# A change to a kernel

A Trainium2 kernel in Tile. Each change is traced through the code before it is run; then its result is given, and at the end why.

## The inputs

From the reference program:

~~~python
D_MODEL = 1024
BATCH = 1
SEQ = 2048
DEPTH = 1
HEAD_DIM = 64
DIL_PAIRS = ((128, 1), (512, 4), (2048, 16))
DIL_HEADS_PER_GROUP = 4
DIL_HEADS = DIL_HEADS_PER_GROUP * len(DIL_PAIRS)
DIL_WIDTH = DIL_HEADS * HEAD_DIM
DIL_OUT_WIDTH = DIL_HEADS_PER_GROUP * HEAD_DIM
SWA_WINDOW = 128
SWA_Q_HEADS = 8
SWA_KV_HEADS = 2
SWA_Q_WIDTH = SWA_Q_HEADS * HEAD_DIM
SWA_KV_WIDTH = SWA_KV_HEADS * HEAD_DIM
ROPE_THETA = 500000.0
ROPE_DIM = HEAD_DIM // 4
D_FF = 4 * D_MODEL
BLOCK = 128
EPS = 1e-6
NEG = -1e30
IN_SIZES = (DIL_WIDTH, DIL_WIDTH, DIL_WIDTH, SWA_Q_WIDTH, SWA_KV_WIDTH, SWA_KV_WIDTH, D_MODEL, D_MODEL)
IN_WIDTH = sum(IN_SIZES)
kernel_name = "hybrid_dilated_swa_sink_gated_block"
_drawn_inputs = setup_inputs
def setup_inputs(seed: int = 0) -> dict:
    key = jax.random.key(seed)
    ks = jax.random.split(key, 16)
    f32 = jnp.float32
    def w(k, shape, fan_in):
        return jax.random.normal(k, shape, f32) * (fan_in ** -0.5)
    def gain(k, shape):
        return 1.0 + 0.02 * jax.random.normal(k, shape, f32)
    x = jax.random.normal(ks[0], (BATCH, SEQ, D_MODEL), f32)
    offset = jax.random.randint(ks[1], (BATCH, 1), 0, 1024, dtype=jnp.int32)
    positions = (offset + jnp.arange(SEQ, dtype=jnp.int32)[None, :]).astype(jnp.int32)
    return {
        "x": x,
        "positions": positions,
        "ln1_g": gain(ks[2], (DEPTH, D_MODEL)),
        "w_in": w(ks[3], (DEPTH, D_MODEL, IN_WIDTH), D_MODEL),
        "q_norm_a": gain(ks[4], (DEPTH, HEAD_DIM)),
        "k_norm_a": gain(ks[5], (DEPTH, HEAD_DIM)),
        "q_norm_b": gain(ks[6], (DEPTH, HEAD_DIM)),
        "k_norm_b": gain(ks[7], (DEPTH, HEAD_DIM)),
        "sinks": 0.5 * jax.random.normal(ks[8], (DEPTH, SWA_Q_HEADS), f32),
        "w_branch_a": w(ks[9], (DEPTH, DIL_OUT_WIDTH, D_MODEL), DIL_OUT_WIDTH),
        "w_branch_b": w(ks[10], (DEPTH, SWA_Q_WIDTH, D_MODEL), SWA_Q_WIDTH),
        "w_out": w(ks[11], (DEPTH, D_MODEL, D_MODEL), D_MODEL),
        "ln2_g": gain(ks[12], (DEPTH, D_MODEL)),
        "w_up": w(ks[13], (DEPTH, D_MODEL, D_FF), D_MODEL),
        "w_down": w(ks[14], (DEPTH, D_FF, D_MODEL), D_FF),
    }
def setup_inputs(seed=0):
    import zlib
    import numpy as np
    out = dict(_drawn_inputs(seed))
    spreads = {}
    factors = {'ln1_g': 8.0,
     'q_norm_a': 8.0,
     'k_norm_a': 8.0,
     'q_norm_b': 8.0,
     'k_norm_b': 8.0,
     'sinks': 200.0,
     'ln2_g': 9.308}
    for name, (base, spread) in spreads.items():
        noise = np.random.default_rng([zlib.crc32(name.encode()), seed]).standard_normal(out[name].shape)
        drawn = base * np.exp(spread * noise) if base else spread * noise
        out[name] = __import__('jax').numpy.asarray(drawn.astype(out[name].dtype))
    for name, factor in factors.items():
        out[name] = (out[name] * factor).astype(out[name].dtype)
    return out
~~~

## The kernel

This version passes the check below. Parts that the changes do not touch are left out, as marked.

~~~python
import math
import numpy as np
import concourse.bass as bass
import concourse.tile as tile
from concourse import mybir
from concourse.masks import make_identity
F32 = mybir.dt.float32
F32R = mybir.dt.float32r
BF16 = mybir.dt.bfloat16
I32 = mybir.dt.int32
AF = mybir.ActivationFunctionType
ALU = mybir.AluOpType
AX = mybir.AxisListType.X
PSUM = bass.MemoryType.PSUM
DRAM = bass.MemoryType.DRAM
P = 128
D = 1024
S = 2048
KD = D // P
NB = S // P
HD = 64
HALF = 8
DFF = 4096
FC = 256
EPS = 1e-6
NEG = -1e30
QA, KA, VA, QB, KB, GA, GB = 0, 768, 1536, 2304, 2816, 3072, 4096
ROPE_THETA = 500000.0
RIGHT = "right"
def _two_pi_terms(total, bits, n):
    out, rest = [], total
    for _ in range(n - 1):
        e = math.floor(math.log2(abs(rest))) - (bits - 1)
        t = math.floor(rest / 2.0 ** e) * 2.0 ** e
        out.append(t)
        rest -= t
    out.append(float(np.float32(rest)))
    return out
def hybrid_layer(tc, x, positions, ln1_g, w_in, q_norm_a, k_norm_a, q_norm_b, k_norm_b, sinks,
# ... lines 40 to 45 left out
    const = tc.alloc_tile_pool(name="const", bufs=1)
    rawp = tc.alloc_tile_pool(name="rawp", bufs=3)
    wap = tc.alloc_tile_pool(name="wap", bufs=16)
    hTp = tc.alloc_tile_pool(name="hTp", bufs=1)
    edge = tc.alloc_tile_pool(name="edge", bufs=1, side=RIGHT)
    edge.tile([P, 56], F32, name="edge_pad")
    att = tc.alloc_tile_pool(name="att", bufs=1, side=RIGHT)
    few = tc.alloc_tile_pool(name="few", bufs=1, side=RIGHT)
    psp = tc.alloc_tile_pool(name="psp", bufs=8, space=PSUM)
    dram = tc.alloc_tile_pool(name="scratch", bufs=1, space=DRAM)
    def raw(name):
        return rawp.tile([P, D], F32, tag="raw", name=name)
    def bank(name):
        return psp.tile([P, 512], F32, tag="ps", name=name)
    def T(name, dtype=F32):
        return att.tile([P, 512], dtype, tag="T", bufs=11, name=name)
    def split(hi, lo, src, eng=None):
        nc.scalar.copy(hi, src)
        (eng or nc.vector).tensor_tensor(lo, src, hi, op=ALU.subtract)
    def mm3(out, lhs, rhs, first, last, more=False):
        nc.tensor.matmul(out, lhs[0], rhs[0], start=first, stop=False, skip_group_check=more)
        nc.tensor.matmul(out, lhs[0], rhs[1], start=False, stop=False, skip_group_check=more)
        nc.tensor.matmul(out, lhs[1], rhs[0], start=False, stop=last, skip_group_check=more)
    ident = const.tile([P, P], F32, name="ident")
    make_identity(nc, ident)
    mhalf = const.tile([P, 10], F32, name="mhalf")
    nc.vector.memset(mhalf, -0.5)
    g1T = const.tile([P, KD], F32, name="g1T")
    g2T = const.tile([P, KD], F32, name="g2T")
    sink_b = few.tile([P, 8], F32, name="sink_b")
    nsink_b = few.tile([P, 8], F32, name="nsink_b")
    gains = att.tile([P, 4, HD], F32, name="gains")
    UW = 264
    hT = hTp.tile([P, KD, S], F32, name="hT")
    hT_dram = dram.tile([P, KD, S], F32, name="hT_dram")
    xin = {}
    def load_x(i):
        xin[i] = raw(f"x{i}")
        nc.sync.dma_start(xin[i], x[i * P:(i + 1) * P, :])
    def rms_scale(src, junk, pool, i, tag):
        ss = pool.tile([P, 1], F32, tag="ss", bufs=2, name=f"ss{tag}{i}")
        nc.scalar.activation(junk, src, AF.Square, scale=1.0 / 32.0, accum_out=ss)
        rs = pool.tile([P, 1], F32, tag="rsx", bufs=2, name=f"rsx{tag}{i}")
        nc.gpsimd.tensor_scalar(ss, ss, EPS, None, op0=ALU.add)
        nc.gpsimd.tensor_tensor(rs, ss, mhalf[:, 0:1], op=ALU.pow)
        return rs
    def hpre(i):
        xt = xin[i]
        junk = att.tile([P, D], BF16, tag="T", bufs=11, name=f"junk{i}")
        rs = rms_scale(xt, junk, few, i, "x")
        nc.vector.tensor_scalar(xt, xt, rs, None, op0=ALU.mult)
    def hpost(i):
        xt = xin.pop(i)
        for half in range(2):
            pt = bank(f"hps{i}_{half}")
            ks = slice(4 * half, 4 * half + 4)
            for j in range(4):
                k = 4 * half + j
                nc.tensor.transpose(pt[:, j * P:(j + 1) * P], xt[:, k * P:(k + 1) * P], ident)
            nc.vector.tensor_tensor(hT[:, ks, i * P:(i + 1) * P], pt.rearrange("p (j t) -> p j t", j=4),
                                    g1T[:, ks].unsqueeze(2).broadcast_to([P, 4, P]), op=ALU.mult)
        nc.sync.dma_start(hT_dram[:, :, i * P:(i + 1) * P], hT[:, :, i * P:(i + 1) * P])
    group_w, group_r = {}, {}
    def wa_tiles(g, k):
        group_w[g, k] = [wap.tile([P, 768], F32R, tag="wa", name=f"wa{e}{g}_{k}") for e in "hl"]
        return group_w[g, k]
    def um_raw(name):
        return few.tile([P, 3, UW], F32, tag="um", bufs=2, name=name).rearrange("p a b -> p (a b)")[:, 0:768]
    def load_group_w(g, k, r=None):
        if r is None:
            r = um_raw(f"rw{g}_{k}") if k in (3, 4) else raw(f"rw{g}_{k}")[:, 0:768]
        group_r[g, k] = r
        if g == 3:
            nc.sync.dma_start(r, w_in[k * P:(k + 1) * P, QB:QB + 768])
        else:
            src = w_in[k * P:(k + 1) * P, 0:3 * 768].rearrange("p (a c) -> p a c", a=3)
            nc.sync.dma_start(r.rearrange("p (a c) -> p a c", a=3), src[:, :, 256 * g:256 * g + 256])
    def split_group_w(g, k):
        hi, lo = wa_tiles(g, k)
        split(hi, lo, group_r.pop((g, k)), nc.gpsimd if k in (1, 4) else nc.vector)
    def load_first_w(k):
        rows = slice(k * P, (k + 1) * P)
        if k in (3, 4, 5, 6):
            load_group_w(0, k, um_raw(f"rw0_{k}") if k > 4 else raw(f"rw0_{k}")[:, 0:768])
            group_r[0, k] = [(group_r[0, k], slice(0, 768))]
            return
        r1, r2 = T(f"rw0a{k}"), T(f"rw0b{k}")[:, 0:256]
        nc.sync.dma_start(r1.rearrange("p (a c) -> p a c", a=2),
                          w_in[rows, 0:2 * 768].rearrange("p (a c) -> p a c", a=2)[:, :, 0:256])
        nc.sync.dma_start(r2, w_in[rows, VA:VA + 256])
        group_r[0, k] = [(r1, slice(0, 512)), (r2, slice(512, 768))]
    def split_first_w(k):
        hi, lo = wa_tiles(0, k)
        for r, cols in group_r.pop((0, k)):
            split(hi[:, cols], lo[:, cols], r, nc.gpsimd if k in (4, 6) else nc.vector)
    masks = att.tile([P, 2, 3, P], F32, name="masks")
    def make_masks():
        nc.gpsimd.memset(masks, 0.0)
        for j, cmp in enumerate((ALU.is_ge, ALU.is_gt)):
            for e in (0, 2):
                nc.gpsimd.affine_select(out=masks[:, j, e, :], in_=masks[:, j, e, :], compare_op=cmp, fill=NEG,
                                        base=0, pattern=[[1, P]], channel_multiplier=-1)
            nc.gpsimd.affine_select(out=masks[:, j, 1, :], in_=masks[:, j, 1, :], compare_op=ALU.is_ge, fill=NEG,
                                    base=0, pattern=[[-1, P]], channel_multiplier=1)
    cs = att.tile([P, 2, 3, NB, HALF], F32, name="cs")
    pos_rows = T("pos_rows", I32)[0:NB, 0:P]
    pos_i = few.tile([P, 2, NB], I32, name="pos_i")
    posf = few.tile([P, 3, NB], F32, name="posf")
    def rope_positions():
        rowf = T("rowf")[0:NB, 0:P]
        nc.vector.tensor_copy(rowf, pos_rows)
        pp = bank("posps")
        nc.tensor.transpose(pp[:, 0:NB], rowf, ident[0:NB, 0:NB])
        nc.vector.tensor_copy(posf[:, 0, :], pp[:, 0:NB])
        nc.vector.tensor_copy(posf[:, 1, :].rearrange("p (r b) -> p b r", b=4),
                              pos_i[:, 0, :].rearrange("p (b r) -> p b r", r=4))
        nc.vector.tensor_copy(posf[:, 2, :], pos_i[:, 1, :])
    def rope_tables(ls):
        inv_freq = np.float32(ROPE_THETA) ** (-np.arange(0, 16, 2, dtype=np.float32) / np.float32(16))
        nl = ls.stop - ls.start
        size = nl * NB * HALF
        flat, nf = T(f"rope{nl}")[:, 0:size], T(f"ropen{nl}")[:, 0:size]
        ang = flat.rearrange("p (n i) -> p n i", i=HALF)
        for i in range(HALF):
            nc.vector.tensor_scalar(ang[:, :, i], posf[:, ls, :].rearrange("p l n -> p (l n)"), float(inv_freq[i]),
                                    None, op0=ALU.mult)
        ni = T(f"ropei{nl}", I32)[:, 0:size]
        for mult in (8192, 1):
            period = 2.0 * math.pi * mult
            nc.vector.tensor_scalar(nf, flat, 1.0 / period, None, op0=ALU.mult)
            nc.vector.tensor_copy(ni, nf)
            nc.vector.tensor_copy(nf, ni)
            for t in _two_pi_terms(period, 7, 5):
                nc.vector.scalar_tensor_tensor(flat, nf, -t, flat, op0=ALU.mult, op1=ALU.add)
        nc.vector.tensor_scalar(flat, flat, 3.1415925, -3.1415925, op0=ALU.min, op1=ALU.max)
        nc.scalar.activation(cs[:, 1, ls].rearrange("p l n i -> p (l n i)"), flat, AF.Sin)
        nc.vector.tensor_scalar(nf, flat, -1.0, None, op0=ALU.mult)
        nc.vector.tensor_tensor(nf, nf, flat, op=ALU.max)
        nc.vector.tensor_scalar(nf, nf, -1.0, math.pi / 2, op0=ALU.mult, op1=ALU.add)
        nc.scalar.activation(cs[:, 0, ls].rearrange("p l n i -> p (l n i)"), nf, AF.Sin)
    blocks = [(g, n) for g in range(4) for n in range(NB)]
    NBL = len(blocks)
    st = [{} for _ in blocks]
    u_dram = [dram.tile([S, UW], F32, name=f"u_dram{g}") for g in range(3)]
    o_dram = dram.tile([P, 6, S], F32, name="o_dram")
    ring = att.tile([P, 3, 12, P], F32R, name="ring")
    def toks(g, n):
        if g == 1:
            return (n // 4) + 4 * P * (n % 4), 4
        if g == 2:
            return n, 16
        return n * P, 1
    def has_prev(t):
        g, n = blocks[t]
        return {0: n > 0, 1: n % 4 > 0, 2: False, 3: n > 0}[g]
    def key_blocks(t):
        if not has_prev(t):
            return [0]
        return [0, 1] if t % 3 == 0 else [1, 0]
    def a_split(t):
        g, n = blocks[t]
        t0, step = toks(g, n)
        src = hT[:, :, bass.ds(t0, P, step=step)]
        hs = st[t]["hs"] = []
        for q in range(2):
            pair = [att.tile([P, 4, P], F32R, tag="hs", bufs=6, name=f"hs{e}{t}_{q}") for e in "hl"]
            split(pair[0], pair[1], src[:, 4 * q:4 * q + 4, :], nc.gpsimd if q or g == 3 else nc.vector)
            hs += [[p[:, k, :] for p in pair] for k in range(4)]
    def a_project(t):
        g, n = blocks[t]
        s = st[t]
        hs = s.pop("hs")
        psA, psB = s["ps"] = bank(f"psA{g}_{n}"), bank(f"psB{g}_{n}")
        for k in range(KD):
            w = group_w[g, k]
            mm3(psA, hs[k], [w_[:, 0:512] for w_ in w], k == 0, k == KD - 1)
            mm3(psB[:, 0:256], hs[k], [w_[:, 512:768] for w_ in w], k == 0, k == KD - 1)
    def a_stats(t):
# ... lines 224 to 228 left out
        ss = few.tile([P, 10], F32, tag="hss", bufs=2, name=f"hss{t}")
        rs = s["rs"] = few.tile([P, 10], F32, tag="hrs", bufs=2, name=f"hrs{t}")
        nv = 128 if g == 3 else 256
        v = s["v"] = att.tile([P, 256], F32, tag="v", bufs=6, name=f"v{t}")
        nc.scalar.activation(sq.rearrange("p h d -> p (h d)"), psA, AF.Square, scale=0.125)
        nc.vector.tensor_reduce(ss[:, 0:8], sq, axis=AX, op=ALU.add)
        if g == 3:
            sqk = few.tile([P, 2, HD], F32, tag="t2", bufs=1, name=f"sqk{t}")
            nc.scalar.activation(sqk.rearrange("p h d -> p (h d)"), psB[:, 0:P], AF.Square, scale=0.125)
            nc.vector.tensor_reduce(ss[:, 8:10], sqk, axis=AX, op=ALU.add)
        nc.gpsimd.tensor_scalar(ss[:, 0:nh], ss[:, 0:nh], EPS, None, op0=ALU.add)
        nc.gpsimd.tensor_tensor(rs[:, 0:nh], ss[:, 0:nh], mhalf[:, 0:nh], op=ALU.pow)
        nc.scalar.copy(v[:, 0:nv], psB[:, 256 - nv:256])
    def a_norm(t):
        g, n = blocks[t]
        s = st[t]
        psA, psB = s.pop("ps")
        rs = s.pop("rs")
        qn = s["qn"] = att.tile([P, 10, HD], F32, tag="qn", bufs=2, name=f"qn{t}")
        if g == 3:
            nc.vector.tensor_tensor(qn[:, 0:8, :].rearrange("p (j e) d -> p e j d", e=2),
                                    psA.rearrange("p (e j d) -> p e j d", e=2, d=HD),
                                    rs[:, 0:8].rearrange("p (e j) -> p e j", e=2).unsqueeze(3)
                                    .broadcast_to([P, 2, 4, HD]), op=ALU.mult)
            nc.vector.tensor_tensor(qn[:, 8:10, :], psB[:, 0:P].rearrange("p (h d) -> p h d", d=HD),
                                    rs[:, 8:10].unsqueeze(2).broadcast_to([P, 2, HD]), op=ALU.mult)
            nh = 10
            for hs, j in ((slice(0, 8), 2), (slice(8, 10), 3)):
                nc.gpsimd.tensor_tensor(qn[:, hs, :], qn[:, hs, :],
                                        gains[:, j:j + 1, :].broadcast_to([P, hs.stop - hs.start, HD]), op=ALU.mult)
        else:
            nh = 8
            nc.vector.tensor_tensor(qn[:, 0:8, :], psA.rearrange("p (h d) -> p h d", d=HD),
                                    rs[:, 0:8].unsqueeze(2).broadcast_to([P, 8, HD]), op=ALU.mult)
            q4 = qn[:, 0:8, :].rearrange("p (a h) d -> p a h d", a=2)
            nc.gpsimd.tensor_tensor(q4, q4, gains[:, 0:2, :].unsqueeze(2).broadcast_to([P, 2, 4, HD]), op=ALU.mult)
        l = g % 3
        t1 = few.tile([P, 10, 16], F32, tag="t1", bufs=1, name=f"t1{t}")
        t2 = few.tile([P, 10, 16], F32, tag="t2", bufs=1, name=f"t2{t}")
        cos = cs[:, 0, l, n:n + 1, :].unsqueeze(2).broadcast_to([P, nh, 2, HALF])
        sin = cs[:, 1, l, n:n + 1, :].unsqueeze(2).broadcast_to([P, nh, 2, HALF])
        rot = qn[:, 0:nh, 0:16].rearrange("p h (e i) -> p h e i", e=2)
        nc.gpsimd.tensor_tensor(t2[:, 0:nh, :].rearrange("p h (e i) -> p h e i", e=2), rot, sin, op=ALU.mult)
        nc.gpsimd.tensor_tensor(t1[:, 0:nh, :].rearrange("p h (e i) -> p h e i", e=2), rot, cos, op=ALU.mult)
        nc.gpsimd.tensor_tensor(qn[:, 0:nh, 0:8], t1[:, 0:nh, 0:8], t2[:, 0:nh, 8:16], op=ALU.subtract)
# ... lines 274 to 291 left out
        for src, ea, eb in parts:
# ... lines 293 to 298 left out
    def c_scores(t):
# ... lines 300 to 312 left out
        mx = few.tile([P, 8], F32, tag="mx", bufs=2, name=f"mx{t}")
        if g == 3:
            nm = few.tile([P, 8], F32, tag="nm", bufs=2, name=f"nm{t}")
            den = few.tile([P, 8], F32, tag="den3", bufs=2, name=f"den{t}")
        else:
            s["u"] = few.tile([P, UW], F32, tag="UT", bufs=4, name=f"ut{t}")
# ... lines 319 to 347 left out
        if g == 3:
            es = few.tile([P, 8], F32, tag="es", bufs=2, name=f"es{t}")
# ... lines 350 to 413 left out
        t0, step = toks(g, n)
# ... lines 415 to 420 left out
    def merge_load(i):
        u = merging[i] = few.tile([P, 3, UW], F32, tag="um", bufs=2, name=f"um{i}")
        for g in range(3):
            nc.sync.dma_start(u[:, g, :], u_dram[g][i * P:(i + 1) * P, :])
    def merge_weigh(i):
        u = merging[i]
        nm, den = u[:, :, 256:260], u[:, :, 260:264]
        mm = few.tile([P, 4], F32, tag="mm", bufs=2, name=f"mm{i}")
        e = few.tile([P, 3, 4], F32, tag="me", bufs=2, name=f"me{i}")
# ... lines 430 to 443 left out
    def merge_out(i):
        u = merging.pop(i)
        pm = bank(f"pm{i}")
        for j in range(2):
            nc.tensor.transpose(pm[:, j * P:(j + 1) * P], u[:, 0, j * P:(j + 1) * P], ident)
        oT = T(f"mT{i}")[:, 0:256]
        nc.scalar.copy(oT, pm[:, 0:256])
        nc.sync.dma_start(o_dram[:, 0:2, i * P:(i + 1) * P], oT.rearrange("p (j t) -> p j t", j=2))
# ... lines 452 to 467 left out
    for j in (0, 2):
        nc.gpsimd.tensor_scalar(gains[:, j, :], gains[:, j, :], 0.125, None, op0=ALU.mult)
    nc.sync.dma_start(sink_b, sinks[0:1, :].broadcast_to([P, 8]))
    nc.gpsimd.tensor_scalar(nsink_b, sink_b, -1.0, None, op0=ALU.mult)
    nc.sync.dma_start(g2T, ln2_g[0].rearrange("(k p) -> p k", p=P), allow_slow_non_contiguous=True)
    for k in range(KD):
# ... lines 474 to 478 left out
    mix_dram = dram.tile([P, KD, S], F32, name="mix_dram")
# ... lines 480 to 484 left out
    def A4(name):
        return pools["A"].tile([P, D], F32R, tag="A", bufs=10, name=name)
    def B4(name, dtype=F32R):
        return pools["B"].tile([P, D], dtype, tag="B", bufs=19, name=name)
    def tmp(name, dtype=F32, shape=(P, 512)):
        return pools["A"].tile(list(shape), dtype, tag="tmp", bufs=4, name=name)
    def wslot(name):
        return pools["w"].tile([P, D], F32R, tag="w", bufs=16, name=name)
    def split_raw(name, r, n=D, eng=None):
        hi, lo = wslot(name + "h"), wslot(name + "l")
        split(hi[:, 0:n], lo[:, 0:n], r[:, 0:n], eng)
        return hi, lo
    def halves(name, src, c0, alloc, eng=None):
        r = raw(name + "r")
        nc.sync.dma_start(r.rearrange("p (k t) -> p k t", k=2), src[:, :, c0:c0 + 512])
        hi, lo = alloc(name + "h"), alloc(name + "l")
        split(hi, lo, r, eng)
        return [(hi[:, e * 512:(e + 1) * 512], lo[:, e * 512:(e + 1) * 512]) for e in range(2)]
    def load_hs(c, k2):
        alloc = A4 if c % 2 == 0 or k2 == 0 else B4
        hs_.setdefault(c, []).extend(halves(f"hs{c}_{k2}", hT_dram[:, 2 * k2:2 * k2 + 2, :], 512 * c, alloc))
    def load_os(c, i2):
        os_.setdefault(c, []).extend(halves(f"os{c}_{i2}", o_dram[:, 2 * i2:2 * i2 + 2, :], 512 * c, B4))
    def gate_weights(hf, m):
        cols = slice(m * P, (m + 1) * P)
        res = gw[hf, m] = []
        for a, c0 in enumerate((GA, GB)):
            r = raw(f"rg{hf}_{m}_{a}")
            nc.sync.dma_start(r.rearrange("p (k n) -> p k n", k=KD), w_src[:, :, c0 + m * P:c0 + (m + 1) * P])
            w = split_raw(f"wg{hf}_{m}_{a}", r, eng=nc.gpsimd if a else nc.vector)
            res.append([[w_[:, k * P:(k + 1) * P] for w_ in w] for k in range(KD)])
        r = raw(f"rb{hf}_{m}")
        rv = r[:, 0:6 * P].rearrange("p (i n) -> p i n", i=6)
        nc.sync.dma_start(rv[:, 0:2, :], wa_src[:, :, cols])
        for e in range(2):
            nc.sync.dma_start(rv[e * HD:(e + 1) * HD, 2:6, :], wb_src[e][:, :, cols])
        w = split_raw(f"wb{hf}_{m}", r, 6 * P, eng=nc.gpsimd)
        res.append([[w_[:, i * P:(i + 1) * P] for w_ in w] for i in range(6)])
    def gate_unit(m, c, a):
        pg = bank(f"pg{m}_{c}_{a}")
        w = gw[c // 2, m][a]
        for k in range(KD):
            mm3(pg, w[k], hs_[c][k], k == 0, k == KD - 1)
        sg = gate[m, c, a] = tmp(f"sig{m}_{c}_{a}")
        nc.scalar.activation(sg, pg, AF.Sigmoid)
    def branch_unit(m, c):
        w = gw[c // 2, m][2]
        for a, js in ((0, (0, 1)), (1, (2, 3, 4, 5))):
            pb = bank(f"pb{m}_{c}_{a}")
            for j in js:
                mm3(pb, w[j], os_[c][j], j == js[0], j == js[-1])
            nc.vector.tensor_tensor(gate[m, c, a], gate[m, c, a], pb, op=ALU.mult)
        nc.vector.tensor_tensor(gate[m, c, 0], gate[m, c, 0], gate[m, c, 1], op=ALU.add)
        nc.sync.dma_start(mix_dram[:, m, 512 * c:512 * c + 512], gate[m, c, 0])
    for t in range(NBL + 5):
        if 0 < t < NBL - 1:
            a_split(t + 1)
        if t < NBL:
            a_project(t)
            g, n = blocks[t]
            if n == NB - 1 and g < 3:
                for k in range(KD):
                    split_group_w(g + 1, k)
# ... lines 548 to 552 left out
            a_stats(t)
            if n == NB - 2 and g < 3:
                for k in range(5):
                    load_group_w(g + 1, k)
        if t == NBL:
            hTp.release()
            wap.release()
            pools["w"] = tc.alloc_tile_pool(name="wp", bufs=16)
            pools["A"] = tc.alloc_tile_pool(name="ga", bufs=1)
            for k2 in range(4):
                load_hs(0, k2)
            gate_weights(0, 0)
        if t + 2 < NB:
            hpost(t + 2)
        if 0 <= t - 1 < NBL and t != NBL:
            b_transpose(t - 1)
        if 0 <= t - 2 < NBL:
# ... lines 570 to 580 left out
        if 0 <= t - 5 < NBL:
            f_outputs(t - 5)
        if t + 3 < NB:
            load_x(t + 3)
            hpre(t + 3)
        m = t - (3 * NB + 5)
        if 0 <= m < NB:
            merge_weigh(m)
            merge_out(m)
        if 0 <= m + 1 < NB:
            merge_load(m + 1)
        if t >= NBL + 1:
# ... lines 593 to 598 left out
    pools["B"] = tc.alloc_tile_pool(name="gb", bufs=1, side=RIGHT)
# ... lines 600 to 611 left out
    gate_weights(0, 2)
    order = [(0, m) for m in range(2, 8)] + [(1, m) for m in range(8)]
    for i, (hf, m) in enumerate(order):
        for c in (2 * hf, 2 * hf + 1):
            for a in range(2):
                gate_unit(m, c, a)
            branch_unit(m, c)
            if c % 2 == 0 and i + 1 < len(order):
                gate_weights(*order[i + 1])
            if hf == 0 and m == 7:
                for k2 in range(4):
                    load_hs(c + 2, k2)
                for i2 in range(3):
                    load_os(c + 2, i2)
    PRODUCTS = (("A11", "B11"), ("S1", "T1"), ("S2", "T2"), ("S4", "B22"), ("S3", "T3"), ("A12", "B21"),
                ("A22", "T4"))
    A_NAMES, B_NAMES = [p[0] for p in PRODUCTS], [p[1] for p in PRODUCTS]
    BANKS = (0, 1, 0, 1, 0, 2, 0)
    HN = 1024
    x2_dram = dram.tile([S, D], F32, name="x2_dram")
    b_dram = [{n: dram.tile([P, 4, 512], F32, name=f"b_dram{hf}_{n}") for n in B_NAMES} for hf in range(2)]
    pools["B"].release()
    pools["A"].release()
    poolT1 = tc.alloc_tile_pool(name="mT1", bufs=1, side=RIGHT, reuse_waits="tile")
    poolS = tc.alloc_tile_pool(name="mS", bufs=1, side=RIGHT, reuse_waits="tile")
    poolO = tc.alloc_tile_pool(name="oO", bufs=1, reuse_waits="tile")
    x2, hn, hb = {}, {}, {}
    def O4(name, tag, bufs, dtype=F32R):
        return poolO.tile([P, D], dtype, tag=tag, bufs=bufs, name=name)
    def norm2_pre(i):
        xt = x2[i]
        junk = O4(f"junky{i}", "junk", 1, BF16)
        rs = rms_scale(xt, junk, poolO, i, "y")
        hn[i] = O4(f"hn{i}", "hn", 2, F32)
        nc.vector.tensor_scalar(hn[i], xt, rs, None, op0=ALU.mult)
    def norm2_post(i):
        hf, c, j = i // 8, i // 4 % 2, i % 4
        xt = hn.pop(i)
        cols = slice(j * P, (j + 1) * P)
        def keep(n, t):
            nc.sync.dma_start(b_dram[hf][n][:, :, cols], t)
        for half in range(2):
            pt = bank(f"h2ps{i}_{half}")
            for q in range(4):
                k = 4 * half + q
                nc.tensor.transpose(pt[:, q * P:(q + 1) * P], xt[:, k * P:(k + 1) * P], ident)
            ks = slice(4 * half, 4 * half + 4)
            t2 = hb[half, c] = poolO.tile([P, 4, P], F32, tag="hb", bufs=6, name=f"hb{i}_{half}")
            nc.vector.tensor_tensor(t2, pt.rearrange("p (j t) -> p j t", j=4),
                                    g2T[:, ks].unsqueeze(2).broadcast_to([P, 4, P]), op=ALU.mult)
        if c == 0:
            keep("B11", hb[0, 0])
            keep("B21", hb[1, 0])
            return
        keep("B22", hb[1, 1])
        def summed(n, a, b):
            t = poolO.tile([P, 4, P], F32, tag="hsum", bufs=3, name=f"hsum{n}_{i}")
            nc.gpsimd.tensor_tensor(t, a, b, op=ALU.subtract)
            keep(n, t)
            return t
        t1 = summed("T1", hb[0, 1], hb[0, 0])
        t2 = summed("T2", hb[1, 1], t1)
        summed("T3", hb[1, 1], hb[0, 1])
        summed("T4", hb[1, 0], t2)
    def load_mix(i):
        r = raw(f"rmix{i}")
        nc.sync.dma_start(r.rearrange("p (k t) -> p k t", k=KD), mix_dram[:, :, i * P:(i + 1) * P])
        mx = O4(f"mh{i}", "mx", 4), O4(f"ml{i}", "mx", 4)
        split(mx[0], mx[1], r)
        x2[i] = O4(f"x2_{i}", "x2", 2, F32)
        nc.sync.dma_start(x2[i], x[i * P:(i + 1) * P, :])
        return mx
    Bops = [{}, {}]
    def token_operand(hf, o):
        n = B_NAMES[o]
        pool = poolT1 if (o < 4 if hf == 0 else 2 <= o < 6) else pools["T2"]
        bufs = 8 if pool is poolT1 else 10
        t = Bops[hf][n] = [pool.tile([P, 4, 512], F32R, tag="t", bufs=bufs, name=f"{n}{e}{hf}") for e in "hl"]
        for q in range(2):
            r = raw(f"rb{hf}_{n}_{q}")
            ks = slice(2 * q, 2 * q + 2)
            rv = r.rearrange("p (k t) -> p k t", k=2)
            nc.sync.dma_start(rv, b_dram[hf][n][:, ks, :])
            split(t[0][:, ks, :], t[1][:, ks, :], rv, nc.gpsimd if q else nc.vector)
    up_src = w_up.rearrange("(h k p) n -> h p k n", p=P, h=2)
    NF = DFF // FC
    def up_operands(hf, f):
        r = []
        for h in range(2):
            r.append(raw(f"rwu{hf}_{f}_{h}").rearrange("p (k n) -> p k n", k=4))
            nc.sync.dma_start(r[h], up_src[h][:, :, f * FC:(f + 1) * FC])
        a11, a21 = r[0][:, :, 0:P], r[0][:, :, P:2 * P]
        a12, a22 = r[1][:, :, 0:P], r[1][:, :, P:2 * P]
        def summed(n, a, b, op, eng):
            t = poolS.tile([P, 4, P], F32, tag="s", bufs=2, name=f"s{n}_{hf}_{f}")
            eng.tensor_tensor(t, a, b, op=op)
            return t
        res = {}
        def put(n, src):
            res[n] = [poolS.tile([P, 4, P], F32R, tag="S", bufs=12, name=f"{n}{e}_{hf}_{f}") for e in "hl"]
            split(res[n][0], res[n][1], src, nc.gpsimd)
        put("A11", a11)
        s1 = summed("1", a21, a22, ALU.add, nc.gpsimd)
        put("S1", s1)
        s2 = summed("2", s1, a11, ALU.subtract, nc.gpsimd)
        put("S2", s2)
        put("S4", summed("4", a12, s2, ALU.subtract, nc.vector))
        put("S3", summed("3", a11, a21, ALU.subtract, nc.vector))
        put("A12", a12)
        put("A22", a22)
        return res
    wo = []
    for k in range(KD):
        r = raw(f"rwo{k}")
        nc.sync.dma_start(r, w_out[k * P:(k + 1) * P, :])
        wo.append(split_raw(f"wo{k}", r, eng=nc.gpsimd if k % 2 else nc.vector))
    order = [8 * hf + 4 * c + j for hf in range(2) for j in range(4) for c in range(2)]
    mx = load_mix(order[0])
    for n, i in enumerate(order):
        nxt = load_mix(order[n + 1]) if n + 1 < NB else None
        for nh in range(2):
            ns = slice(nh * 512, (nh + 1) * 512)
            po = bank(f"po{i}_{nh}")
            for k in range(KD):
                ks = slice(k * P, (k + 1) * P)
                mm3(po, [t[:, ks] for t in mx], [t[:, ns] for t in wo[k]], k == 0, k == KD - 1)
            nc.vector.tensor_tensor(x2[i][:, ns], x2[i][:, ns], po, op=ALU.add)
        nc.sync.dma_start(x2_dram[i * P:(i + 1) * P, :], x2[i])
        if n > 0:
            norm2_post(order[n - 1])
        norm2_pre(i)
        if 10 <= n < 14:
            token_operand(0, n - 10)
        mx = nxt
    A_next = up_operands(0, 0)
    norm2_post(order[-1])
    poolO.release()
    pools["w"].release()
    pools["T2"] = tc.alloc_tile_pool(name="mT2", bufs=1, side=RIGHT, reuse_waits="tile")
    poolU = tc.alloc_tile_pool(name="mU", bufs=1, reuse_waits="tile")
    poolF = tc.alloc_tile_pool(name="mF", bufs=1, reuse_waits="tile")
    u_ops_dram = [[dram.tile([P, 7, 4, 2, P], F32, name=f"u2_dram{hf}_{F}") for F in range(NF // 2)] for hf in range(2)]
    def Ft(name):
        return poolF.tile([P, 512], F32, tag="f", bufs=3, name=name)
    def up_products(hf, f, A, B, then):
        u = poolU.tile([P, 7, 512], F32, tag="u", bufs=2, name=f"u_{hf}_{f}")
        a11, a21, a12, a22 = u[:, 0, :], Ft(f"a21_{hf}_{f}"), u[:, 5, :], u[:, 6, :]
        ps = [bank(f"p{n}{hf}_{f}") for n in "abc"]
        def relu2(t, src=None):
            nc.scalar.activation(t, t if src is None else src, AF.Relu)
            nc.scalar.activation(t, t, AF.Square)
        for i, (a, b) in enumerate(PRODUCTS):
            p, more = ps[BANKS[i]], i not in (0, 1, 5)
            for k in range(4):
                mm3(p, [t[:, k, :] for t in A[a]], [t[:, k, :] for t in B[b]], k == 0 and not more, k == 3, more)
            if i == 0:
                nc.scalar.copy(a11, p)
            elif i == 1:
                nc.scalar.copy(a22, p)
            elif i == 2:
                nc.scalar.copy(a21, p)
            elif i == 3:
                nc.vector.tensor_tensor(a21, a21, p, op=ALU.add)
                relu2(a21)
            elif i == 4:
                nc.vector.tensor_tensor(a22, a22, p, op=ALU.add)
                relu2(a22)
                nc.vector.tensor_tensor(u[:, 1, :], a21, a22, op=ALU.add)
            elif i == 5:
                nc.vector.tensor_tensor(a11, a11, p, op=ALU.add)
                relu2(a11)
                nc.vector.tensor_tensor(u[:, 2, :], u[:, 1, :], a11, op=ALU.subtract)
                nc.vector.tensor_tensor(u[:, 4, :], a11, a21, op=ALU.subtract)
            else:
                relu2(a12, p)
                nc.vector.tensor_tensor(u[:, 3, :], a12, u[:, 2, :], op=ALU.subtract)
            then(i)
        nc.sync.dma_start(u_ops_dram[hf][f // 2][:, :, :, f % 2, :], u.rearrange("p o (j t) -> p o j t", j=4))
    Wops = {}
    def down_operands(F, ns, fs, quarter, temp):
        ts = {}
        for n in B_NAMES:
            for f in fs:
                b = [[quarter(f, m, n_) for n_ in range(2)] for m in range(2)]
                if n[0] == "B":
                    src = b[int(n[1]) - 1][int(n[2]) - 1]
                else:
                    x_, y_ = {"T1": (b[0][1], b[0][0]), "T2": (b[1][1], ts.get(f)), "T3": (b[1][1], b[0][1]),
                              "T4": (b[1][0], ts.get(f))}[n]
                    if n in ("T3", "T4") and n not in ns:
                        continue
                    src = ts[f] if n in ("T2", "T4") else temp(n, f)
                    nc.vector.tensor_tensor(src, x_, y_, op=ALU.subtract)
                    if n == "T1":
                        ts[f] = src
                if n in ns:
                    if (F, n) not in Wops:
                        Wops[F, n] = pools["T2"].tile([P, 2, 2, 512], F32R, tag="t", bufs=10, name=f"w{n}_{F}")
                    t = Wops[F, n]
                    split(t[:, 0, f, :], t[:, 1, f, :], src, nc.gpsimd)
    def down_rows(F, f, m):
        t0 = (2 * F + f) * FC + m * P
        return slice(t0, t0 + P)
    def first_down_operands():
        for f in range(2):
            r = []
            for m in range(2):
                r.append(raw(f"rwd0_{f}_{m}"))
                nc.sync.dma_start(r[m], w_down[down_rows(0, f, m), :])
            down_operands(0, B_NAMES[0:4], [f], lambda f, m, n: r[m][:, n * 512:(n + 1) * 512],
                          lambda n, f: Ft(f"w{n}s0_{f}"))
    def next_down_operands(F, ns):
        b = {}
        for f in range(2):
            for m in range(2):
                for n in range(2):
                    b[f, m, n] = poolS.tile([P, 512], F32, tag="S", bufs=12, name=f"rwd{F}_{f}_{m}_{n}")
                    nc.sync.dma_start(b[f, m, n], w_down[down_rows(F, f, m), n * 512:(n + 1) * 512])
        down_operands(F, ns, range(2), lambda f, m, n: b[f, m, n],
                      lambda n, f: poolS.tile([P, 512], F32, tag="S" if n == "T1" else "s",
                                              bufs=12 if n == "T1" else 2, name=f"w{n}s{F}_{f}"))
    for hf in range(2):
        if hf == 0:
            for o in range(4, 7):
                token_operand(0, o)
        for f in range(NF):
            A = A_next
            last = f == NF - 1
            def then(i):
                if hf == 0 and last and i < 5:
                    token_operand(1, i + 2)
            up_products(hf, f, A, Bops[hf], then)
            if f + 1 < NF or hf == 0:
                A_next = up_operands(hf + last, 0 if last else f + 1)
            if hf == 0 and f in (NF - 4, NF - 3):
                token_operand(1, f - (NF - 4))
            if hf == 1 and f == NF - 5:
                first_down_operands()
    poolF.release()
    poolU.release()
    poolV = tc.alloc_tile_pool(name="mV", bufs=1, reuse_waits="tile")
    acc = []
    for p in range(8):
        a = poolT1.tile([P, 2, D], F32, tag="t", bufs=8, name=f"acc{p}")
        for c in range(2):
            i = 8 * (p // 4) + 4 * c + p % 4
            nc.sync.dma_start(a[:, c, :], x2_dram[i * P:(i + 1) * P, :])
        acc.append(a)
    GOES = ((0, 0), (1, 1), (0, 1), (0, 1), (1, 1), (0, 0), (1, 0))
    LAST = {3: (0, 1), 4: (1, 1), 5: (0, 0), 6: (1, 0)}
    def u_operand(F, g, o):
        hf, j = g // 2, 2 * (g % 2)
        r = raw(f"ru{F}_{g}_{o}")[:, 0:512]
        nc.sync.dma_start(r.rearrange("p (j f t) -> p j f t", j=2, f=2), u_ops_dram[hf][F][:, o, j:j + 2, :, :])
        t = poolV.tile([P, 2, 512], F32R, tag="v", bufs=9, name=f"uo{F}_{g}_{o}")
        split(t[:, 0, :], t[:, 1, :], r, nc.gpsimd)
        return t.rearrange("p h (j f t) -> p h j f t", j=2, f=2)
    NFF = NF // 2
    for F in range(NFF):
        for g in range(4):
            ps = [[bank(f"pd{F}_{g}_{q}_{b}") for b in range(3)] for q in range(2)]
            for i in range(7):
                U = u_operand(F, g, i)
                if F == 0 and g == 0 and i == 0:
                    next_down_operands(0, B_NAMES[4:7])
                w = Wops[F, B_NAMES[i]]
                first = i in (0, 1, 5)
                for q in range(2):
                    p = ps[q][BANKS[i]]
                    for f in range(2):
                        mm3(p, [U[:, e, q, f, :] for e in range(2)], [w[:, e, f, :] for e in range(2)],
                            f == 0 and first, f == 1, not first)
                for q in range(2):
                    p = ps[q][BANKS[i]]
                    c, n = GOES[i]
                    ns = slice(n * 512, (n + 1) * 512)
                    t = acc[2 * g + q][:, c, ns]
                    nc.vector.tensor_tensor(t, t, p, op=ALU.add)
                    if F == NFF - 1 and i in LAST:
                        pr = 2 * g + q
                        b = 8 * (pr // 4) + 4 * c + pr % 4
                        nc.sync.dma_start(out[b * P:(b + 1) * P, ns], t)
            if g == 1 and F + 1 < NFF:
                next_down_operands(F + 1, B_NAMES)
    for pool in (poolV, pools["T2"], poolS, poolT1, edge, dram, psp, rawp, const):
        pool.release()
_INS = ['x', 'positions', 'ln1_g', 'w_in', 'q_norm_a', 'k_norm_a', 'q_norm_b', 'k_norm_b', 'sinks',
        'w_branch_a', 'w_branch_b', 'w_out', 'ln2_g', 'w_up', 'w_down']
def kernel(**inputs):
# ... lines 901 to 904 left out
    for name in _INS:
        a = np.ascontiguousarray(inputs[name])
        arrays[f"in_{name}_dram"] = a
        args.append(nc.dram_tensor(f"in_{name}_dram", a.shape, mybir.dt.from_np(a.dtype), kind="ExternalInput").ap())
    args.append(nc.dram_tensor("out_0_dram", (1, S, D), F32, kind="ExternalOutput").ap())
# ... lines 910 to 914 left out
~~~

## The check

Each version is built for the chip and then run in the instruction-level simulator with its race detector on. The run must end, and the outputs must be finite and agree with the reference within bounds. A version can fail by a data race, a semaphore race, a deadlock, NaN or inf, wrong values, a read of memory that it has not written, or a refusal by the build. The simulator fills memory that was never written with NaN and refuses most reads of bytes that still belong to an earlier tile. Tile gives a tile its slot at its first write; tiles of one tag take their slots in the order in which the code first writes them, while other ready work may be reordered; a deadlock over slots is found when the kernel is built. The race detector takes semaphore waits and drains, with what follows from them, as order. Queue order serves between TensorE's matmuls and transposes, except in the row-tile case below; on another engine it does not order a compute instruction's write after an earlier compute instruction's read, whatever the distance. It also counts as data races, when nothing orders them, two engines on one PSUM bank and 32-partition quadrant, reads included; two matmuls from different row tiles of one tiling mode into one bank and quadrant; and two Pool instructions in which different Q7 cores both read or both write the same 16 partitions, the cores being counted from each operand's start partition. A wait on an engine's compute instruction covers its earlier compute instructions. Most reads of SBUF or PSUM bytes last written under another tensor's name are refused, padding included.

## Change 1, to the kernel above

~~~diff
--- before.py
+++ after.py
@@ -644,7 +644,7 @@
         rs = rms_scale(xt, junk, poolO, i, "y")
         hn[i] = O4(f"hn{i}", "hn", 2, F32)
         nc.vector.tensor_scalar(hn[i], xt, rs, None, op0=ALU.mult)
-    def norm2_post(i):
+    def norm2_post(i, tile_hb, tile_sum):
         hf, c, j = i // 8, i // 4 % 2, i % 4
         xt = hn.pop(i)
         cols = slice(j * P, (j + 1) * P)
@@ -656,7 +656,7 @@
                 k = 4 * half + q
                 nc.tensor.transpose(pt[:, q * P:(q + 1) * P], xt[:, k * P:(k + 1) * P], ident)
             ks = slice(4 * half, 4 * half + 4)
-            t2 = hb[half, c] = poolO.tile([P, 4, P], F32, tag="hb", bufs=6, name=f"hb{i}_{half}")
+            t2 = hb[half, c] = tile_hb(i, half)
             nc.vector.tensor_tensor(t2, pt.rearrange("p (j t) -> p j t", j=4),
                                     g2T[:, ks].unsqueeze(2).broadcast_to([P, 4, P]), op=ALU.mult)
         if c == 0:
@@ -665,7 +665,7 @@
             return
         keep("B22", hb[1, 1])
         def summed(n, a, b):
-            t = poolO.tile([P, 4, P], F32, tag="hsum", bufs=3, name=f"hsum{n}_{i}")
+            t = tile_sum(n, i)
             nc.gpsimd.tensor_tensor(t, a, b, op=ALU.subtract)
             keep(n, t)
             return t
@@ -673,6 +673,10 @@
         t2 = summed("T2", hb[1, 1], t1)
         summed("T3", hb[1, 1], hb[0, 1])
         summed("T4", hb[1, 0], t2)
+    def hb_tile(i, half):
+        return poolO.tile([P, 4, P], F32, tag="hb", bufs=6, name=f"hb{i}_{half}")
+    def hsum_tile(n, i):
+        return poolO.tile([P, 4, P], F32, tag="hsum", bufs=3, name=f"hsum{n}_{i}")
     def load_mix(i):
         r = raw(f"rmix{i}")
         nc.sync.dma_start(r.rearrange("p (k t) -> p k t", k=KD), mix_dram[:, :, i * P:(i + 1) * P])
@@ -692,7 +696,7 @@
             ks = slice(2 * q, 2 * q + 2)
             rv = r.rearrange("p (k t) -> p k t", k=2)
             nc.sync.dma_start(rv, b_dram[hf][n][:, ks, :])
-            split(t[0][:, ks, :], t[1][:, ks, :], rv, nc.gpsimd if q else nc.vector)
+            split(t[0][:, ks, :], t[1][:, ks, :], rv, nc.gpsimd if q and (hf, o) > (0, 3) else nc.vector)
     up_src = w_up.rearrange("(h k p) n -> h p k n", p=P, h=2)
     NF = DFF // FC
     def up_operands(hf, f):
@@ -737,14 +741,14 @@
                 mm3(po, [t[:, ks] for t in mx], [t[:, ns] for t in wo[k]], k == 0, k == KD - 1)
             nc.vector.tensor_tensor(x2[i][:, ns], x2[i][:, ns], po, op=ALU.add)
         nc.sync.dma_start(x2_dram[i * P:(i + 1) * P, :], x2[i])
-        if n > 0:
-            norm2_post(order[n - 1])
-        norm2_pre(i)
+        if 0 < n < NB - 1:
+            norm2_post(order[n - 1], hb_tile, hsum_tile)
+        if n < NB - 2:
+            norm2_pre(i)
         if 10 <= n < 14:
             token_operand(0, n - 10)
         mx = nxt
     A_next = up_operands(0, 0)
-    norm2_post(order[-1])
     poolO.release()
     pools["w"].release()
     pools["T2"] = tc.alloc_tile_pool(name="mT2", bufs=1, side=RIGHT, reuse_waits="tile")
@@ -753,6 +757,14 @@
     u_ops_dram = [[dram.tile([P, 7, 4, 2, P], F32, name=f"u2_dram{hf}_{F}") for F in range(NF // 2)] for hf in range(2)]
     def Ft(name):
         return poolF.tile([P, 512], F32, tag="f", bufs=3, name=name)
+    def late_norm2(i):
+        xt = hn[i] = raw(f"x2l{i}")
+        nc.sync.dma_start(xt, x2_dram[i * P:(i + 1) * P, :])
+        junk = raw(f"hbl{i}")
+        rs = rms_scale(xt, junk, poolS, i, "z")
+        nc.vector.tensor_scalar(xt, xt, rs, None, op0=ALU.mult)
+        norm2_post(i, lambda i, half: junk[:, half * 512:(half + 1) * 512].rearrange("p (k t) -> p k t", k=4),
+                   lambda n, i: Ft(f"hsl{n}{i}").rearrange("p (k t) -> p k t", k=4))
     def up_products(hf, f, A, B, then):
         u = poolU.tile([P, 7, 512], F32, tag="u", bufs=2, name=f"u_{hf}_{f}")
         a11, a21, a12, a22 = u[:, 0, :], Ft(f"a21_{hf}_{f}"), u[:, 5, :], u[:, 6, :]
@@ -830,6 +842,11 @@
         down_operands(F, ns, range(2), lambda f, m, n: b[f, m, n],
                       lambda n, f: poolS.tile([P, 512], F32, tag="S" if n == "T1" else "s",
                                               bufs=12 if n == "T1" else 2, name=f"w{n}s{F}_{f}"))
+    u_raw = {}
+    def u_load(F, g, o):
+        hf, j = g // 2, 2 * (g % 2)
+        r = u_raw[F, g, o] = raw(f"ru{F}_{g}_{o}")[:, 0:512]
+        nc.sync.dma_start(r.rearrange("p (j f t) -> p j f t", j=2, f=2), u_ops_dram[hf][F][:, o, j:j + 2, :, :])
     for hf in range(2):
         if hf == 0:
             for o in range(4, 7):
@@ -840,9 +857,17 @@
             def then(i):
                 if hf == 0 and last and i < 5:
                     token_operand(1, i + 2)
+            if last and hf == 0:
+                A_next = up_operands(1, 0)
+            if last and hf == 1:
+                for o in range(3):
+                    u_load(0, 0, o)
             up_products(hf, f, A, Bops[hf], then)
-            if f + 1 < NF or hf == 0:
-                A_next = up_operands(hf + last, 0 if last else f + 1)
+            if not last:
+                A_next = up_operands(hf, f + 1)
+            if hf == 0 and f == 3:
+                for i in order[-2:]:
+                    late_norm2(i)
             if hf == 0 and f in (NF - 4, NF - 3):
                 token_operand(1, f - (NF - 4))
             if hf == 1 and f == NF - 5:
@@ -851,20 +876,21 @@
     poolU.release()
     poolV = tc.alloc_tile_pool(name="mV", bufs=1, reuse_waits="tile")
     acc = []
-    for p in range(8):
-        a = poolT1.tile([P, 2, D], F32, tag="t", bufs=8, name=f"acc{p}")
-        for c in range(2):
-            i = 8 * (p // 4) + 4 * c + p % 4
-            nc.sync.dma_start(a[:, c, :], x2_dram[i * P:(i + 1) * P, :])
-        acc.append(a)
+    def load_acc(g):
+        for p in (2 * g, 2 * g + 1):
+            a = poolT1.tile([P, 2, D], F32, tag="t", bufs=8, name=f"acc{p}")
+            for c in range(2):
+                i = 8 * (p // 4) + 4 * c + p % 4
+                nc.sync.dma_start(a[:, c, :], x2_dram[i * P:(i + 1) * P, :])
+            acc.append(a)
+    load_acc(0)
     GOES = ((0, 0), (1, 1), (0, 1), (0, 1), (1, 1), (0, 0), (1, 0))
     LAST = {3: (0, 1), 4: (1, 1), 5: (0, 0), 6: (1, 0)}
     def u_operand(F, g, o):
-        hf, j = g // 2, 2 * (g % 2)
-        r = raw(f"ru{F}_{g}_{o}")[:, 0:512]
-        nc.sync.dma_start(r.rearrange("p (j f t) -> p j f t", j=2, f=2), u_ops_dram[hf][F][:, o, j:j + 2, :, :])
+        if (F, g, o) not in u_raw:
+            u_load(F, g, o)
         t = poolV.tile([P, 2, 512], F32R, tag="v", bufs=9, name=f"uo{F}_{g}_{o}")
-        split(t[:, 0, :], t[:, 1, :], r, nc.gpsimd)
+        split(t[:, 0, :], t[:, 1, :], u_raw.pop((F, g, o)), nc.gpsimd)
         return t.rearrange("p h (j f t) -> p h j f t", j=2, f=2)
     NFF = NF // 2
     for F in range(NFF):
@@ -872,6 +898,8 @@
             ps = [[bank(f"pd{F}_{g}_{q}_{b}") for b in range(3)] for q in range(2)]
             for i in range(7):
                 U = u_operand(F, g, i)
+                if F == 0 and i == 3 and g < 3:
+                    load_acc(g + 1)
                 if F == 0 and g == 0 and i == 0:
                     next_down_operands(0, B_NAMES[4:7])
                 w = Wops[F, B_NAMES[i]]
~~~

### Trace

1. The hunks, in order.
 a. `norm2_post` takes two tile makers; `hb_tile` and `hsum_tile` keep the old poolO tags `hb` (6) and `hsum` (3).
 b. `token_operand` moves its `q == 1` subtraction from Pool to Vector for `(hf, o) <= (0, 3)`.
 c. The `wo` loop posts `order[0..13]` only, and pre-normalizes only those.
 d. `late_norm2(i)`: two `raw` tiles (tag `raw`, 3 slots), `ss`/`rsx` tags in poolS, `Ft` tiles (tag `f`, 3), two banks (tag `ps`, 8).
 e. `u_load` is separated from `u_operand`, with dict `u_raw`.
 f. In the hf loop, `up_operands(1, 0)` and three `u_load`s move before the last `up_products`; `late_norm2` runs for `order[-2:]` after `hf == 0, f == 3`.
 g. `load_acc(g)` splits the accumulator loads; `u_operand` pops `u_raw`.

2. Hunks a and c. `order` ends with hf=1, j=3: c=0 gives 11, c=1 gives 15. At n=14 `norm2_post(order[13])` runs and no pre; at n=15 neither. So 11 and 15 are left for `late_norm2`, while both rows are still stored by `nc.sync.dma_start(x2_dram[i * P:(i + 1) * P, :], x2[i])`. Block 11 must come before 15 because `summed` reads `hb[0, 0]` and `hb[1, 0]`; it does.

3. Are the late blocks in time for their readers? They write `b_dram[1]`, columns 384:512. The first reader is `token_operand(1, 0)` at f=12, after f=3. `token_operand(0, ·)` reads `b_dram[0]`, fed by the first eight entries of `order`, all posted by n=8. In time.

4. Hunk b: Python compares `(0, 3) > (0, 3)` as False, so operands 0 to 3 use Vector. SBUF operands, same shapes, legal on Vector. Closed.

5. Space. The new tags in poolS are four `[P, 1]` tiles, at most 128 bytes with 32-byte padding. In the poolO phase: w 65536, T1 65536, S 28672, raw 12288, O 53248 (junk 2048, hn 8192, hb 12288, hsum 6144, mx 16384, x2 8192) plus 128, const about 616, edge 224: 226248 bytes, and 226376 now. The physical 224 KiB is 229376, so 3000 bytes remain. The Trainium skill names a 16 KiB scratch reserve, but the earlier version already exceeds 208 KiB and builds, so that reserve is not the bound here. No space fault shows.

6. `late_norm2` by hand needs the slots left by the preceding call. At f=3 the code runs `up_products(0, 3, ...)`, then `A_next = up_operands(hf, f + 1)`, i.e. `up_operands(0, 4)`, then `late_norm2(11)` and `late_norm2(15)`. `up_operands(0, 4)` takes `r[0]` = `rwu0_4_0` and `r[1]` = `rwu0_4_1`, two of the three `raw` slots.

7. When is `r[1]` free? It holds `a12` and `a22`; its last reader is `put("A22", a22)`. `put` makes two tiles with `tag="S", bufs=12`. Seven names times two is 14 tiles against 12 slots. All tiles of (0, 3) are free once its products end, so A11, S1, S2, S4, S3, A12 of (0, 4) fill slots 0 to 11. A22's two tiles need the slots of A11 of (0, 4). Those are read only by product 0 of `up_products(0, 4)`. In the earlier version this works because product 0 needs only A11, B11 and a bank. Thus `r[1]` stays held until product 0 of (0, 4) has run.

8. `r[0]` holds `a11` and `a21`; its last reader is the S3 sum, whose `s` and `S` slots come free without product 0. So `r[0]` is released on its own.

9. The late `raw` tiles, in code order, with three slots X, Y, Z:
 - X = `r[0]`, Y = `r[1]`, Z is free once its earlier tile ends.
 - `x2l11` and `hbl11` take Z and X. Square writes `junk`, the scale rewrites `xt`, the transposes read `xt`, and Vector writes both halves of `hbl11`.
 - `x2l11` is released after its transposes. `hbl11` is not: `hb[0, 0]` and `hb[1, 0]` are views of it, read by `summed("T1", hb[0, 1], hb[0, 0])` and `summed("T4", hb[1, 0], t2)` in the post of 15.
 - `x2l15` takes the slot that `x2l11` left.
 - `hbl15` needs a third slot. `hbl11` and `x2l15` hold two, and Y holds `r[1]`.

10. Could `hbl15` get a slot by `x2l15` or `hbl11` ending? `x2l15` ends after its transposes, which need `xt` scaled by `rs`, which comes from `nc.scalar.activation(junk, src, AF.Square, ...)`; that instruction is the first write of `hbl15`. `hbl11` ends after sums reading `hb[0, 1]`, a view of `hbl15`. Neither can end first, so only `r[1]` can supply the slot. If slots were handed out strictly in rotation, `x2l15` itself would wait on Y, so the dependence on `r[1]` is no lighter.

11. Can product 0 of (0, 4) run before `hbl15` exists, and free `r[1]`? Its operands permit it: A11 of (0, 4) and B11 are ready. Its output is `bank(f"p{n}{hf}_{f}")`, tag `ps`. In code order the tag's first writes are `h2ps11_0`, `h2ps11_1`, `h2ps15_0`, `h2ps15_1`, then `pa0_4`. Tiles of one tag are first written in code order, so `pa0_4` cannot be written before the transposes into `h2ps15_0`. Eight banks do not help, since the order of first writes is what binds. Those transposes need the scaled `x2l15`, hence `hbl15`.

12. The ring is closed: `hbl15` waits for the slot of `rwu0_4_1`; that waits for A22 of (0, 4); A22 waits for the `S` slots of A11; those wait for product 0 of (0, 4); its bank comes after `h2ps15_0` in tag order; `h2ps15_0` waits for `hbl15`. Every link is a slot or data dependence, so other ready work cannot break it.

13. Hunk f, moved `up_operands(1, 0)`: does it close a similar ring? A11 of (1, 0) waits for product 1 of (0, 15) and A12 for product 6; A22 waits for product 0 of (1, 0), whose B11 was loaded at f=12. The products of (0, 15) use `Bops[0]` and none of these. `token_operand(1, 2..6)` may wait for `raw` slots, but product 0 of (1, 0) needs none of them. No ring.

14. Hunks e and g. `u_load(0, 0, 0..2)` reads `u_ops_dram[0][0]`, written after f=1 of hf=0; product 0 of (1, 15) depends on no `u_load`, so `raw` slots come free. `load_acc(g + 1)` runs at i=3 of group g with F=0, ahead of `acc[2 * g + q]` for the next group; eight tiles fit eight `t` slots. Both close.

15. `Ft` in the late sums: T1, T2, T3 take three slots and T4 takes T1's after T2 and the store; a21 of f=3 is already read. No ring of its own.

16. Ranking: the ring in step 12 is met on every schedule, at f=3 of the first half, when the build assigns slots. The other places closed. The forecast is a deadlock over `raw`, `S` and `ps`, found by the build. What remains uncertain is only how strictly first-write order binds `ps`.

Verdict before the run: it deadlocks (chance of passing: 6 in 100).

### Result

The version deadlocked.

~~~text
DeadlockException: Deadlock detected!
Tile A22h_0_4_15998 (needed by I-16000, InstTensorCopy from kernel.py::63) is waiting for a slot of tag 'S' of pool 'mS' (bufs=12); all of that tag's slots are held by A11h_0_4_15966, A11l_0_4_15967, A12h_0_4_15994, A12l_0_4_15995, S1h_0_4_15972, S1l_0_4_15973, S2h_0_4_15978, S2l_0_4_15979, S3h_0_4_15990, S3l_0_4_15991, S4h_0_4_15984, S4l_0_4_15985.
Tile hbl15_16027 (needed by I-16029, InstActivation from kernel.py::87) is waiting for a slot of tag 'raw' of pool 'rawp' (bufs=3); all of that tag's slots are held by hbl11_16004, rwu0_4_1_15964, x2l15_16025.
If the tiles on a line above must be live at the same time, raise bufs= for their tag or give some of them another tag.
  line 938, in kernel: with tile.TileContext(nc, schedule_with_timeline_sim=True) as tc:
~~~

## Trying a fix

Step 12 found this ring. `hbl15` waits on `raw`, held by `hbl11`, `x2l15` and `rwu0_4_1`; `A22h_0_4` waits on the 12 `S` slots, two of them A11's. Tracing `late_norm2` before `up_operands(0, 4)` keeps `rwu0_4_1` out.

~~~diff
--- before.py
+++ after.py
@@ -864,9 +864,9 @@
                     u_load(0, 0, o)
             up_products(hf, f, A, Bops[hf], then)
-            if not last:
-                A_next = up_operands(hf, f + 1)
             if hf == 0 and f == 3:
                 for i in order[-2:]:
                     late_norm2(i)
+            if not last:
+                A_next = up_operands(hf, f + 1)
             if hf == 0 and f in (NF - 4, NF - 3):
                 token_operand(1, f - (NF - 4))
~~~

The late `raw` tiles now wait at most for `rwu0_3_1`, freed after product 0 of (0, 3), whose bank precedes `h2ps11_0`. Three slots then suffice, and the `raw` tiles of up_operands(0, 4) wait only for late tiles that end without it. No tile or byte is added. The remaining risk is a fault hidden behind this one, in the moved `up_operands(1, 0)`, the early `u_load` calls or `load_acc`; each traces without a ring, so a pass is likely. Chance of passing: 86 in 100.

The patched version passed the check.

The run confirms that the patched version builds and passes; it was not run on a chip. The patch cures the fault by the order of the code alone: the `raw` tiles of `up_operands(0, 4)` now come behind those of the late blocks. No run tested the moved `up_operands(1, 0)`, the `u_load` calls or `load_acc` alone. "wait at most for `rwu0_3_1`" is too narrow: four late tiles share three slots, so one also waits for `x2l11` to end.

## Why change 1 failed

The rule that decides the case is given under "The check": tiles of one tag are first written in the order in which the code writes them. Free banks therefore do not let a later product overtake an earlier transpose of the same tag.

Before the change, the wait of A22 for product 0 was harmless because no transpose stood between `up_operands` and `up_products` inside the hf loop. `norm2_post(order[-1])` came before that loop, though after `up_operands(0, 0)`. Its transposes did stand ahead of product 0 of (0, 0), but its SBUF tiles came from `poolO`, so it waited for no `raw` slot and closed no ring.

On a chip. The build stops while the instructions are being ordered, so no program exists and nothing reaches a chip.

The trace in hindsight. The forecast was right, by the true cause. Step 11 decided it, setting the `ps` order of `h2ps15_0` before `pa0_4` against the slots counted in steps 7 and 9; these steps hold.

Step 12 is false in "Every link is a slot or data dependence": with eight banks, the link from `pa0_4` to `h2ps15_0` is the order of first writes within a tag.

The doubt of step 16 is settled only indirectly. The message lists no `ps` tile as waiting for a slot, yet the A11 tiles of (0, 4) are still held, which fits product 0 being held back by that order. The pass does not single out this link, since the patch puts `rwu0_4_1` behind the late `raw` tiles.

To carry over. When work taking slots of a small tag is placed between the making of prefetched operands and their first use, list which slots those operands still hold and what frees them. Check also whether the new work's first write in another shared tag, here `ps`, comes ahead of that freeing instruction.
